# A change to a kernel

A Trainium2 kernel in Tile. Each change is traced through the code before it is run; then its result is given, and at the end why.

## The inputs

From the reference program:

~~~python
D_MODEL = 1024
BATCH = 1
SEQ = 512
DEPTH = 1
N_META = 16
D_RNN = 1280
RNN_BLOCK = 128
N_RNN_BLOCKS = D_RNN // RNN_BLOCK
RNN_CONV = 4
LRU_C = 8.0
RET_HEADS = 4
RET_DK = D_MODEL // RET_HEADS
RET_DV = 2 * RET_DK
RET_CHUNK = 128
ROPE_BASE = 10000.0
D_FF = 3 * D_MODEL
FFN_CONV = 3
EPS = 1e-6
IN_WIDTHS = (D_RNN, D_RNN, RET_HEADS * RET_DK, RET_HEADS * RET_DK,
             RET_HEADS * RET_DV, RET_HEADS * RET_DV, D_MODEL, D_MODEL)
D_IN = sum(IN_WIDTHS)
IN_SPLITS = tuple(sum(IN_WIDTHS[:i + 1]) for i in range(len(IN_WIDTHS) - 1))
kernel_name = 'hybrid_rglru_retention_convffn'
_drawn_inputs = setup_inputs
def setup_inputs(seed: int = 0) -> dict:
    key = jax.random.key(seed)
    ks = jax.random.split(key, 24)
    f32 = jnp.float32
    def nrm(k, shape, scale):
        return jax.random.normal(k, shape, f32) * scale
    u = jax.random.uniform(ks[10], (DEPTH, D_RNN), f32, 0.9, 0.999)
    a_base = u ** (1.0 / LRU_C)
    lru_lambda = jnp.log(a_base) - jnp.log1p(-a_base)
    return {
        'x': nrm(ks[0], (BATCH, SEQ, D_MODEL), 1.0),
        'meta_tokens': nrm(ks[1], (N_META, D_MODEL), 1.0),
        'norm_mix_g': 1.0 + nrm(ks[2], (DEPTH, D_MODEL), 0.01),
        'w_in': nrm(ks[3], (DEPTH, D_MODEL, D_IN), D_MODEL ** -0.5),
        'rnn_conv_w': nrm(ks[4], (DEPTH, RNN_CONV, D_RNN), RNN_CONV ** -0.5),
        'rnn_conv_b': nrm(ks[5], (DEPTH, D_RNN), 0.01),
        'rg_a_w': nrm(ks[6], (DEPTH, N_RNN_BLOCKS, RNN_BLOCK, RNN_BLOCK), RNN_BLOCK ** -0.5),
        'rg_a_b': nrm(ks[7], (DEPTH, D_RNN), 0.01),
        'rg_x_w': nrm(ks[8], (DEPTH, N_RNN_BLOCKS, RNN_BLOCK, RNN_BLOCK), RNN_BLOCK ** -0.5),
        'rg_x_b': nrm(ks[9], (DEPTH, D_RNN), 0.01),
        'lru_lambda': lru_lambda,
        'w_branch_rnn': nrm(ks[11], (DEPTH, D_RNN, D_MODEL), D_RNN ** -0.5),
        'w_branch_ret': nrm(ks[12], (DEPTH, RET_HEADS * RET_DV, D_MODEL), (RET_HEADS * RET_DV) ** -0.5),
        'w_out': nrm(ks[13], (DEPTH, D_MODEL, D_MODEL), D_MODEL ** -0.5),
        'norm_ffn_g': 1.0 + nrm(ks[14], (DEPTH, D_MODEL), 0.01),
        'w_up': nrm(ks[15], (DEPTH, D_MODEL, 2 * D_FF), D_MODEL ** -0.5),
        'ffn_conv_w': nrm(ks[16], (DEPTH, FFN_CONV, 2 * D_FF), FFN_CONV ** -0.5),
        'ffn_conv_b': nrm(ks[17], (DEPTH, 2 * D_FF), 0.01),
        'w_down': nrm(ks[18], (DEPTH, D_FF, D_MODEL), D_FF ** -0.5),
        'norm_final_g': 1.0 + nrm(ks[19], (D_MODEL,), 0.01),
    }
def setup_inputs(seed=0):
    import zlib
    import numpy as np
    out = dict(_drawn_inputs(seed))
    spreads = {}
    factors = {'norm_mix_g': 7.023,
     'rnn_conv_b': 3.202,
     'rg_a_b': 40.959,
     'rg_x_b': 33.898,
     'norm_ffn_g': 34.042,
     'ffn_conv_b': 33.389,
     'norm_final_g': 32.203}
    for name, (base, spread) in spreads.items():
        noise = np.random.default_rng([zlib.crc32(name.encode()), seed]).standard_normal(out[name].shape)
        drawn = base * np.exp(spread * noise) if base else spread * noise
        out[name] = __import__('jax').numpy.asarray(drawn.astype(out[name].dtype))
    for name, factor in factors.items():
        out[name] = (out[name] * factor).astype(out[name].dtype)
    return out
~~~

## The kernel

This version passes the check below.

~~~python
from contextlib import ExitStack
import concourse.bass as bass
import concourse.tile as tile
from concourse import mybir
from concourse.masks import make_identity
from concourse._compat import with_exitstack
F32 = mybir.dt.float32
F16 = mybir.dt.float16
AF = mybir.ActivationFunctionType
ORDERED = {mybir.EngineType.PE, mybir.EngineType.Activation, mybir.EngineType.DVE}
ALU = mybir.AluOpType
P = 128
T = 528
NM = 16
SEQ = 512
D = 1024
KD = D // P
DR = 1280
NR = DR // P
HEADS = 4
DFF = 3072
KF = DFF // P
T0 = NM - 2
TQ = T - T0
EPS = 1e-6
SW = 2.0 ** 8
S_XN = 4.0
S_XR = 4.0
S_QK = 4.0
S_S = 1.0
S_V = 4.0
S_OA = 1.0
S_OB = 4.0
S_MX = 1.0
S_X2 = 1.0
S_ACT = 2.0 ** -4
JB = [(b * P, min(P, T - b * P)) for b in range(5)]
I0 = [max(T0, j0) for j0, _ in JB]
SOFF = [0]
for _i0 in I0:
    SOFF.append(SOFF[-1] + T - _i0)
SC = SOFF[-1]
@with_exitstack
def hybrid_block_kernel(ctx, tc, x, meta, norm_mix_g, w_in, conv_w, conv_b, rg_a_w, rg_a_b,
                        rg_x_w, rg_x_b, lam, w_brnn, w_bret, w_out, norm_ffn_g, w_up,
                        fconv_w, fconv_b, w_down, norm_final_g, rope_t, decay_t, out):
    nc = tc.nc
    const = ctx.enter_context(tc.tile_pool(name="const", bufs=1))
    big = ctx.enter_context(tc.tile_pool(name="big", bufs=11))
    wraw = ctx.enter_context(tc.tile_pool(name="wraw", bufs=2))
    wsp = ctx.enter_context(tc.tile_pool(name="wsp", bufs=5))
    work = ctx.enter_context(tc.tile_pool(name="work", bufs=8))
    small = ctx.enter_context(tc.tile_pool(name="small", bufs=4))
    psum_scope = ExitStack()
    psum = psum_scope.enter_context(tc.tile_pool(name="psum", bufs=4, space=bass.MemoryType.PSUM))
    def bigt(shape, dtype, name):
        return big.tile(shape, dtype, name=name, tag="big")
    def wtile(name):
        return work.tile([P, T], F32, name=name, tag="w")
    def acc(name):
        return psum.tile([P, 2, 512], F32, name=name, tag="acc")
    def split(hi, lo, src, s):
        nc.scalar.activation(hi, src, AF.Copy, scale=s)
        nc.vector.scalar_tensor_tensor(lo, src, s, hi, op0=ALU.mult, op1=ALU.subtract)
    last_load = [None]
    def load(dst, src):
        if last_load[0] is None:
            last_load[0] = nc.sync.dma_start(dst, src)
        else:
            with tc.issue_after(last_load[0].ins):
                last_load[0] = nc.sync.dma_start(dst, src)
    def kmaj(w, k0, nk, c0, ncol):
        return w[k0 * P:(k0 + nk) * P, c0:c0 + ncol].rearrange("(k p) c -> p k c", p=P)
    units = []
    def unit(nk, ncol, parts):
        units.append((nk, ncol, parts))
        return len(units) - 1
    o_ur, o_ug, o_q, o_k, o_v, o_gr, o_ga, o_gb = 0, 1280, 2560, 3584, 4608, 6656, 8704, 9728
    u_ur = []
    for n in range(2):
        u_ur.append((unit(8, P, [(0, 0, kmaj(w_in, 0, 8, o_ur + P * n, P))]), 0))
    for i in range(1, 5):
        u = unit(8, 256, [(0, 0, kmaj(w_in, 0, 8, o_ur + 256 * i, 256))])
        u_ur += [(u, 0), (u, P)]
    u_q, u_k = [], []
    for h in range(HEADS):
        u_q.append(unit(8, 256, [(0, 0, kmaj(w_in, 0, 8, o_q + 256 * h, 256))]))
        u_k.append(unit(8, 256, [(0, 0, kmaj(w_in, 0, 8, o_k + 256 * h, 256))]))
    u_ug = [unit(8, 256, [(0, 0, kmaj(w_in, 0, 8, o_ug + 256 * i, 256))]) for i in range(5)]
    u_v, u_gr = {}, {}
    def add_v(h):
        u_v[h] = [unit(4, 512, [(0, 0, kmaj(w_in, 4 * a, 4, o_v + 512 * h, 512))]) for a in range(2)]
    def add_gr(h):
        u_gr[h] = [unit(8, 256, [(0, 0, kmaj(w_in, 0, 8, o_gr + 512 * h + 256 * a, 256))]) for a in range(2)]
    add_v(0)
    add_v(1)
    add_gr(0)
    add_v(2)
    add_gr(1)
    add_v(3)
    add_gr(2)
    add_gr(3)
    u_g, u_ba, u_bb = [], [], []
    for c in range(KD):
        u_g.append(unit(8, 256, [(0, 0, kmaj(w_in, 0, 8, o_ga + P * c, P)),
                                 (0, P, kmaj(w_in, 0, 8, o_gb + P * c, P))]))
        u_ba.append(unit(10, P, [(0, 0, kmaj(w_brnn, 0, 10, P * c, P))]))
        u_bb.append(unit(16, P, [(0, 0, kmaj(w_bret, 0, 16, P * c, P))]))
    u_out = [unit(2, 1024, [(0, 0, kmaj(w_out, 2 * a, 2, 0, 1024))]) for a in range(4)]
    u_up = []
    for j in range(12):
        u_up.append([unit(8, 256, [(0, 0, kmaj(w_up, 0, 8, a * DFF + 256 * j, 256))]) for a in range(2)])
    u_dn = [unit(2, 1024, [(0, 0, kmaj(w_down, 2 * a, 2, 0, 1024))]) for a in range(12)]
    wviews = []
    def unit_load(pieces=2):
        nk, ncol, parts = units[len(wviews)]
        raw = wraw.tile([P, 2048], F32, name="raw")
        wt = wsp.tile([P, 2, 2048], F16, name="wt")
        n = nk * ncol
        rv = raw[:, :n].rearrange("p (k c) -> p k c", k=nk)
        for k0, c0, ap in parts:
            load(rv[:, k0:k0 + ap.shape[1], c0:c0 + ap.shape[2]], ap)
        wviews.append([wt[:, a, :n].rearrange("p (k c) -> p k c", k=nk) for a in range(2)])
        hf = n // pieces
        def step(a):
            sl = slice(a * hf, (a + 1) * hf)
            return lambda: split(wt[:, 0, sl], wt[:, 1, sl], raw[:, sl], SW)
        return [step(a) for a in range(pieces)]
    def prefetch(upto):
        while len(wviews) < min(upto, len(units)):
            for step in unit_load():
                step()
    AHEAD = 3
    def get(u):
        prefetch(u + AHEAD)
        return wviews[u]
    eps_t = const.tile([P, 1], F32, name="eps_t")
    nc.vector.memset(eps_t, EPS)
    warm = const.tile([P, 1], F32, name="warm")
    nc.scalar.activation(warm, eps_t, AF.Sqrt)
    ident = const.tile([P, P], F32, name="ident")
    make_identity(nc, ident)
    ones = const.tile([P, P], F32, name="ones")
    nc.vector.memset(ones, 1.0)
    vt1 = const.tile([P, P], F32, name="vt1")
    vt2 = const.tile([P, 144], F32, name="vt2")
    xh = bigt([P, KD, T + 3], F16, "xh")
    xl = bigt([P, KD, T + 3], F16, "xl")
    nc.vector.memset(xh[:, :, 0:3], 0.0)
    nc.vector.memset(xl[:, :, 0:3], 0.0)
    gmix = bigt([P, D], F32, "gmix")
    def rms_scale(src, rows, name):
        junk = work.tile([P, D], F16, name="junk", tag="w")
        ss = small.tile([P, 1], F32, name="ss")
        nc.scalar.activation(junk[:rows], src, AF.Square, accum_out=ss[:rows])
        sd = small.tile([P, 1], F32, name="sd")
        nc.scalar.activation(sd[:rows], ss[:rows], AF.Sqrt, scale=1.0 / D, bias=eps_t[:rows])
        rs = small.tile([P, 1], F32, name="rs")
        nc.vector.reciprocal(rs[:rows], sd[:rows])
        return rs
    def norm_rows(src, rows, g_bc, xn):
        rs = rms_scale(src, rows, "n")
        for a in range(2):
            sl = slice(a * 512, (a + 1) * 512)
            nc.vector.scalar_tensor_tensor(xn[:rows, sl], src[:, sl], rs[:rows], g_bc[:rows, sl],
                                           op0=ALU.mult, op1=ALU.mult)
    def norm_transpose(rows, xhd, xld, s, xn):
        pt = acc("ptr")
        pv = pt.rearrange("p a (b c) -> p (a b) c", c=P)
        for a in range(2):
            for k in range(4 * a, 4 * a + 4):
                nc.tensor.transpose(pv[:, k, :rows], xn[:rows, k * P:(k + 1) * P], ident[:rows, :rows])
            sl = slice(4 * a, 4 * a + 4)
            split(xhd[:, sl], xld[:, sl], pv[:, sl, :rows], s)
    def norm_tile(src, rows, g_bc, xhd, xld, s, xn):
        norm_rows(src, rows, g_bc, xn)
        norm_transpose(rows, xhd, xld, s, xn)
    x2 = x.rearrange("o t d -> (o t) d")
    xin = []
    for i in range(2):
        xt = bigt([P, 2, D], F32, f"xin{i}")
        xin.append(xt)
    xmeta = bigt([P, D], F32, "xmeta")
    load(xin[0][:, 0], x2[0:P])
    load(gmix, norm_mix_g.partition_broadcast(P))
    load(xmeta[:NM], meta)
    load(xin[0][:, 1], x2[P:2 * P])
    wa_steps = unit_load()
    load(xin[1][:, 0], x2[2 * P:3 * P])
    wb_steps = unit_load()
    load(xin[1][:, 1], x2[3 * P:4 * P])
    xn_t = [bigt([P, 2, D], F32, f"xn{i}") for i in range(2)]
    def project(ps, wv, col, x_h, x_l, halves, nk, k0=0, start=True, stop=True):
        wh, wl = wv
        for k in range(nk):
            for a, (w_, x_) in enumerate(((wh, x_h), (wh, x_l), (wl, x_h))):
                for hf, (c0, n) in enumerate(halves):
                    nc.tensor.matmul(ps[:, hf, :n], w_[:, k, col:col + P], x_[:, k0 + k, c0:c0 + n],
                                     start=start and k == 0 and a == 0,
                                     stop=stop and k == nk - 1 and a == 2)
    XF = 3
    HR = [(0, 267), (264, 267)]
    HT = [(XF, 264), (XF + 264, 264)]
    HQ = [(XF + T0, 257), (XF + T0 + 257, 257)]
    def project_half(ps, wv, col, x_h, x_l, halves, hf):
        wh, wl = wv
        c0, n = halves[hf]
        for k in range(KD):
            for a, (w_, x_) in enumerate(((wh, x_h), (wh, x_l), (wl, x_h))):
                nc.tensor.matmul(ps[:, hf, :n], w_[:, k, col:col + P], x_[:, k, c0:c0 + n],
                                 start=k == 0 and a == 0, stop=k == KD - 1 and a == 2)
    early = {}
    def first_half(n):
        early[n] = ps = acc("ps")
        u, col = u_ur[n]
        project_half(ps, wviews[u], col, xh, xl, HR, 0)
    def xn_slot(i):
        return xn_t[(i + 1) % 2][:, ((i + 1) // 2) % 2]
    def first_rows(i):
        if i < 0:
            norm_rows(xmeta[:NM], NM, gmix, xn_t[0][:, 0])
        else:
            norm_rows(xin[i // 2][:, i % 2], P, gmix, xn_slot(i))
    def first_transpose(i):
        if i < 0:
            norm_transpose(NM, xh[:, :, 3:3 + NM], xl[:, :, 3:3 + NM], S_XN, xn_t[0][:, 0])
        else:
            c0 = 3 + NM + P * i
            norm_transpose(P, xh[:, :, c0:c0 + P], xl[:, :, c0:c0 + P], S_XN, xn_slot(i))
    with tc.manual_schedule(engines=ORDERED):
        first_rows(0)
        first_rows(-1)
        first_transpose(0)
        first_rows(1)
        first_transpose(-1)
        for step in wa_steps:
            step()
        first_transpose(1)
        first_rows(2)
        first_half(0)
        for step in wb_steps:
            step()
        first_transpose(2)
        first_rows(3)
        first_half(1)
        w1_steps = unit_load(4)
        for step in w1_steps[:2]:
            step()
        first_transpose(3)
        for step in w1_steps[2:]:
            step()
        first_half(2)
    v1 = work.tile([P, T], F32, name="v1", tag="w")
    v2 = work.tile([P, T], F32, name="v2", tag="w")
    nc.gpsimd.dma_start(v1[0:40, 0:P], conv_w.rearrange("j (n p) -> (j n) p", p=P))
    nc.gpsimd.dma_start(v1[40:50, 0:P], conv_b.rearrange("(n p) -> n p", p=P))
    nc.gpsimd.dma_start(v1[50:60, 0:P], rg_a_b.rearrange("(n p) -> n p", p=P))
    nc.gpsimd.dma_start(v1[60:70, 0:P], rg_x_b.rearrange("(n p) -> n p", p=P))
    nc.gpsimd.dma_start(v1[70:80, 0:P], lam.rearrange("(n p) -> n p", p=P))
    nc.gpsimd.dma_start(v1[80:128, 0:P], fconv_b.rearrange("(n p) -> n p", p=P))
    fcw = fconv_w.rearrange("j (n p) -> (j n) p", p=P)
    nc.gpsimd.dma_start(v2[:, 0:P], fcw[0:P])
    nc.gpsimd.dma_start(v2[0:16, P:2 * P], fcw[P:144])
    nc.gpsimd.dma_start(v2[16:24, P:2 * P], norm_ffn_g.rearrange("(n p) -> n p", p=P))
    pt = acc("ptr")
    nc.tensor.transpose(pt[:, 0, 0:P], v1[:, 0:P], ident)
    nc.tensor.transpose(pt[:, 0, P:2 * P], v2[:, 0:P], ident)
    nc.tensor.transpose(pt[:, 0, 2 * P:2 * P + 24], v2[0:24, P:2 * P], ident[0:24, 0:24])
    nc.vector.tensor_copy(vt1, pt[:, 0, 0:P])
    nc.vector.tensor_scalar_mul(vt2, pt[:, 0, P:P + 144], 1.0 / (SW * S_X2))
    gfT = const.tile([P, KD], F32, name="gfT")
    nc.vector.tensor_copy(gfT, pt[:, 0, 2 * P + 16:2 * P + 24])
    b_conv, b_a, b_x, b_ff = vt1[:, 40:50], vt1[:, 50:60], vt1[:, 60:70], vt1[:, 80:128]
    cwr = const.tile([P, 40], F32, name="cwr")
    nc.vector.tensor_scalar_mul(cwr, vt1[:, 0:40], 1.0 / (SW * S_XN))
    lv = vt1[:, 70:80]
    sp = const.tile([P, 8, NR], F32, name="sp")
    nc.vector.tensor_scalar(sp[:, 0], lv, -1.0, 0.0, op0=ALU.mult, op1=ALU.max)
    nc.scalar.activation(sp[:, 1], lv, AF.Abs)
    nc.scalar.activation(sp[:, 2], sp[:, 1], AF.Exp, scale=-1.0)
    nc.vector.tensor_scalar_add(sp[:, 3], sp[:, 2], 2.0)
    nc.vector.reciprocal(sp[:, 4], sp[:, 3])
    nc.vector.tensor_mul(sp[:, 4], sp[:, 4], sp[:, 2])
    nc.vector.tensor_mul(sp[:, 5], sp[:, 4], sp[:, 4])
    nc.vector.memset(sp[:, 6], 1.0 / 15.0)
    for m in (13, 11, 9, 7, 5, 3, 1):
        nc.vector.tensor_mul(sp[:, 6], sp[:, 6], sp[:, 5])
        nc.vector.tensor_scalar_add(sp[:, 6], sp[:, 6], 1.0 / m)
    nc.vector.tensor_mul(sp[:, 6], sp[:, 6], sp[:, 4])
    nc.vector.scalar_tensor_tensor(sp[:, 7], sp[:, 6], 2.0, sp[:, 0], op0=ALU.mult, op1=ALU.add)
    cneg = const.tile([P, NR], F32, name="cneg")
    cpos = const.tile([P, NR], F32, name="cpos")
    nc.vector.tensor_scalar_mul(cneg, sp[:, 7], -8.0)
    nc.vector.tensor_scalar_mul(cpos, sp[:, 7], 8.0)
    half_r = [bigt([P, 5, T], F32, f"r{i}") for i in range(2)]
    half_t = [bigt([P, 5, T], F32, f"t{i}") for i in range(2)]
    half_x = [bigt([P, 5, T], F32, f"xr{i}") for i in range(2)]
    def part(hv, n):
        return hv[n // 5][:, n % 5]
    gw = {}
    for nm, src in (("a", rg_a_w), ("x", rg_x_w)):
        raw = wraw.tile([P, 2048], F32, name="raw")
        wt = const.tile([P, 2, NR, P], F16, name="gw" + nm)
        rv = raw[:, :DR].rearrange("p (n j) -> p n j", n=NR)
        load(rv, src.rearrange("n i j -> i n j"))
        for a in range(2):
            sl = slice(5 * a, 5 * a + 5)
            split(wt[:, 0, sl], wt[:, 1, sl], rv[:, sl], SW)
        gw[nm] = wt
    xr_split = {}
    def rnn_conv(n):
        if n in early:
            ps = early.pop(n)
            u, col = u_ur[n]
            project_half(ps, wviews[u], col, xh, xl, HR, 1)
        else:
            ps = acc("ps")
            u, col = u_ur[n]
            project(ps, get(u), col, xh, xl, HR, KD)
        xr = part(half_x, n)
        xv = xr.rearrange("p (a b) -> p a b", a=2)
        nc.scalar.activation(xv, ps[:, :, 3:267], AF.Identity, scale=cwr[:, 30 + n:31 + n], bias=b_conv[:, n:n + 1])
        for j in (2, 1, 0):
            nc.vector.scalar_tensor_tensor(xv, ps[:, :, j:j + 264], cwr[:, 10 * j + n:10 * j + n + 1], xv,
                                           op0=ALU.mult, op1=ALU.add)
        xs = work.tile([P, 2, 1, T], F16, name="xs", tag="w")
        split(xs[:, 0, 0], xs[:, 1, 0], xr, S_XR)
        xr_split[n] = xs
    def rnn_gates(n):
        xs = xr_split.pop(n)
        xr = part(half_x, n)
        for nm, bias, dst in (("a", b_a, part(half_r, n)), ("x", b_x, None)):
            ps = acc("ps")
            wv = [gw[nm][:, a, n:n + 1] for a in range(2)]
            project(ps, wv, 0, xs[:, 0], xs[:, 1], [(0, 264), (264, 264)], 1)
            if dst is None:
                dst = wtile("gi")
            nc.scalar.activation(dst.rearrange("p (a b) -> p a b", a=2), ps[:, :, :264], AF.Sigmoid,
                                 scale=1.0 / (SW * S_XR), bias=bias[:, n:n + 1])
            if nm == "x":
                nc.vector.tensor_mul(xr, xr, dst)
    def rnn_decay(n):
        r, t = part(half_r, n), part(half_t, n)
        nc.scalar.activation(t, r, AF.Tanh, scale=cpos[:, n:n + 1])
        nc.scalar.activation(r, r, AF.Exp, scale=cneg[:, n:n + 1])
        a2 = wtile("a2")
        nc.vector.tensor_mul(a2, r, r)
        nc.vector.scalar_tensor_tensor(t, a2, 1.0, t, op0=ALU.add, op1=ALU.mult)
    def rnn_scan(n):
        r, t, xr = part(half_r, n), part(half_t, n), part(half_x, n)
        nc.scalar.activation(t, t, AF.Sqrt)
        nc.vector.tensor_mul(t, t, xr)
        nc.vector.tensor_tensor_scan(xr, r, t, 0.0, op0=ALU.mult, op1=ALU.add)
    for n in range(NR):
        rnn_conv(n)
        if n > 0:
            rnn_gates(n - 1)
    rope = bigt([P, 2, T], F32, "rope")
    nc.sync.dma_start(rope, rope_t.rearrange("a p t -> p a t"))
    qk = []
    def rotary(u, dst, halves, n, c0, s):
        wv = get(u)
        pp = []
        for m in range(2):
            ps = acc("ps")
            project(ps, wv, m * P, xh, xl, halves, KD)
            pp.append(ps)
        nh = n // 2
        cs = rope[:, 0, c0:c0 + n].rearrange("p (a b) -> p a b", a=2)
        sn = rope[:, 1, c0:c0 + n].rearrange("p (a b) -> p a b", a=2)
        for m in range(2):
            t1, t2 = wtile("t1"), wtile("t2")
            v1_ = t1[:, :n].rearrange("p (a b) -> p a b", a=2)
            v2_ = t2[:, :n].rearrange("p (a b) -> p a b", a=2)
            nc.vector.tensor_mul(v1_, pp[m][:, :, :nh], cs)
            nc.vector.tensor_mul(v2_, pp[1 - m][:, :, :nh], sn)
            nc.vector.tensor_tensor(t1[:, :n], t1[:, :n], t2[:, :n], op=ALU.subtract if m == 0 else ALU.add)
            split(dst[:, m, 0, :n], dst[:, m, 1, :n], t1[:, :n], s)
    for h in range(HEADS):
        t = bigt([P, 2, 2, 2, T], F16, f"qk{h}")
        qk.append(t)
        rotary(u_q[h], t[:, 0], HQ, TQ, T0, S_QK / (SW * S_XN))
        if h == 0:
            rnn_gates(NR - 1)
            for n in range(NR):
                rnn_decay(n)
        rotary(u_k[h], t[:, 1], HT, T, 0, S_QK / 16.0 / (SW * S_XN))
        if h == 1:
            for n in range(NR):
                rnn_scan(n)
    oah = bigt([P, NR, TQ], F16, "oah")
    oal = bigt([P, NR, TQ], F16, "oal")
    for n in range(NR):
        ps = acc("ps")
        project(ps, get(u_ug[n // 2]), (n % 2) * P, xh, xl, HQ, KD)
        g = wtile("g")
        nc.scalar.activation(g[:, :TQ].rearrange("p (a b) -> p a b", a=2), ps[:, :, :257], AF.Gelu_apprx_tanh,
                             scale=1.0 / (SW * S_XN))
        nc.vector.tensor_mul(g[:, :TQ], g[:, :TQ], part(half_x, n)[:, T0:])
        split(oah[:, n], oal[:, n], g[:, :TQ], S_OA)
    dec = bigt([P, HEADS, T + NM], F32, "dec")
    nc.sync.dma_start(dec, decay_t.rearrange("h p t -> p h t"))
    sc = []
    def scores(h):
        if h % 2 == 0:
            st2 = bigt([P, 2, 2, SC], F16, f"sc{h}")
            sc.extend([st2[:, 0], st2[:, 1]])
        st = sc[h]
        q, k = qk[h][:, 0], qk[h][:, 1]
        krep = work.tile([P, 2, 2, P], F16, name="krep", tag="w")
        for m in range(2):
            nc.vector.tensor_copy(krep[:, m].rearrange("p a (r t) -> p a r t", t=NM),
                                  k[:, m, :, None, T - NM:T].broadcast_to([P, 2, P // NM, NM]))
        def group(pieces):
            ps = acc("ps")
            for bank, b, c0, n in pieces:
                j0 = JB[b][0]
                i = 0
                for m in range(2):
                    for kk, qq in ((0, 0), (0, 1), (1, 0)):
                        kv = k[:, m, kk, j0:j0 + P] if b < 4 else krep[:, m, kk]
                        nc.tensor.matmul(ps[:, bank, :n], kv,
                                         q[:, m, qq, I0[b] - T0 + c0:I0[b] - T0 + c0 + n],
                                         start=i == 0, stop=i == 5)
                        i += 1
            for bank, b, c0, n in pieces:
                dc = I0[b] - JB[b][0] + c0 if b < 4 else T
                f = wtile("sf")
                nc.vector.scalar_tensor_tensor(f[:, :n], ps[:, bank, :n], S_S / (S_QK * S_QK),
                                               dec[:, h, dc:dc + n], op0=ALU.mult, op1=ALU.mult)
                o = SOFF[b] + c0
                split(st[:, 0, o:o + n], st[:, 1, o:o + n], f[:, :n], 1.0)
        group([(0, 0, 0, 257), (1, 0, 257, 257)])
        group([(0, 1, 0, T - I0[1]), (1, 2, 0, T - I0[2])])
        group([(0, 3, 0, T - I0[3]), (1, 4, 0, T - I0[4])])
    for h in range(HEADS):
        scores(h)
    xlast = const.tile([P, KD, 2, NM], F16, name="xlast")
    nc.vector.tensor_copy(xlast[:, :, 0], xh[:, :, XF + T - NM:XF + T])
    nc.vector.tensor_copy(xlast[:, :, 1], xl[:, :, XF + T - NM:XF + T])
    vv, oraw, rstd, ob = {}, {}, {}, {}
    def values(h):
        vt = bigt([P, 2, 5, 512], F16, f"v{h}")
        wa, wb = get(u_v[h][0]), get(u_v[h][1])
        for b, (j0, nb) in enumerate(JB):
            if b % 2 == 0:
                ps = acc("ps")
            pb = ps[:, b % 2]
            i = 0
            if b == 4:
                for r, wr in enumerate((wa, wb)):
                    for a in range(2):
                        for g in range(4):
                            m = 2 * NM if a == 0 else NM
                            xs = xlast[:, 4 * r + g].rearrange("p a t -> p (a t)")
                            nc.tensor.matmul(pb[32 * g:32 * g + m], xs[:, :m], wr[a][:, g],
                                             start=r == 0 and a == 0, stop=r == 1 and a == 1,
                                             tile_position=(0, 32 * g))
                split(vt[:, 0, b], vt[:, 1, b], pb, S_V / (SW * S_XN))
                continue
            for k in range(KD):
                w_h, w_l = (wa if k < 4 else wb)
                for x_, w_ in ((xh, w_h), (xh, w_l), (xl, w_h)):
                    nc.tensor.matmul(pb, x_[:, k, XF + j0:XF + j0 + nb], w_[:, k % 4], start=i == 0, stop=i == 23)
                    i += 1
            split(vt[:, 0, b], vt[:, 1, b], pb, S_V / (SW * S_XN))
        vv[h] = vt
    def retention_out(h):
        vt, st = vv.pop(h), sc[h]
        ot = bigt([P, 4, TQ], F32, f"or{h}")
        ssum = wtile("ssum")
        for d in range(4):
            ps = acc("ps")
            for hf in range(2):
                lo_i, hi_i = T0 + 257 * hf, T0 + 257 * (hf + 1)
                todo = []
                for b in range(5):
                    s0 = max(I0[b], lo_i)
                    if s0 < hi_i:
                        for va, sa in ((0, 0), (0, 1), (1, 0)):
                            todo.append((b, s0, va, sa))
                for i, (b, s0, va, sa) in enumerate(todo):
                    o = SOFF[b] + s0 - I0[b]
                    nc.tensor.matmul(ps[:, hf, s0 - lo_i:257], vt[:, va, b, d * P:(d + 1) * P],
                                     st[:, sa, o:o + hi_i - s0], start=i == 0, stop=i == len(todo) - 1)
            un = 1.0 / (S_V * S_S)
            pv = ps[:, :, :257]
            nc.vector.tensor_scalar_mul(ot[:, d].rearrange("p (a b) -> p a b", a=2), pv, un)
            sq = ssum if d == 0 else wtile("sq")
            nc.scalar.activation(sq[:, :TQ].rearrange("p (a b) -> p a b", a=2), pv, AF.Square, scale=un)
            if d > 0:
                nc.vector.tensor_add(ssum[:, :TQ], ssum[:, :TQ], sq[:, :TQ])
        oraw[h], rstd[h] = ot, ssum
    def head_norm(h):
        ssum = rstd[h]
        ps = acc("ps")
        for hf in range(2):
            nc.tensor.matmul(ps[:, hf, :257], ones, ssum[:, hf * 257:(hf + 1) * 257], start=True, stop=True)
        rt = work.tile([P, T], F32, name="rt", tag="rt", bufs=2)
        nc.scalar.activation(rt[:, :TQ].rearrange("p (a b) -> p a b", a=2), ps[:, :, :257], AF.Sqrt,
                             scale=1.0 / 512.0, bias=eps_t)
        nc.vector.reciprocal(rt[:, :TQ], rt[:, :TQ])
        rstd[h] = rt
    def gated(h):
        ot = oraw.pop(h)
        obt = bigt([P, 2, 4, TQ], F16, f"ob{h}")
        for d in range(4):
            ps = acc("ps")
            project(ps, get(u_gr[h][d // 2]), (d % 2) * P, xh, xl, HQ, KD)
            if d == 0:
                head_norm(h)
                rt = rstd.pop(h)
            nc.vector.tensor_mul(ot[:, d], ot[:, d], rt[:, :TQ])
            g = wtile("g")
            nc.scalar.activation(g[:, :TQ].rearrange("p (a b) -> p a b", a=2), ps[:, :, :257], AF.Silu,
                                 scale=1.0 / (SW * S_XN))
            nc.vector.tensor_mul(g[:, :TQ], g[:, :TQ], ot[:, d])
            split(obt[:, 0, d], obt[:, 1, d], g[:, :TQ], S_OB)
        ob[h] = obt
    values(0)
    values(1)
    retention_out(0)
    gated(0)
    values(2)
    retention_out(1)
    gated(1)
    values(3)
    retention_out(2)
    gated(2)
    retention_out(3)
    gated(3)
    mx = [bigt([P, 4, 2, TQ], F16, f"mx{i}") for i in range(2)]
    HH = [(0, 257), (257, 257)]
    for c in range(KD):
        wg = get(u_g[c])
        sg = []
        for m in range(2):
            ps = acc("ps")
            project(ps, wg, m * P, xh, xl, HQ, KD)
            s = wtile("sg")
            nc.scalar.activation(s[:, :TQ].rearrange("p (a b) -> p a b", a=2), ps[:, :, :257], AF.Sigmoid,
                                 scale=1.0 / (SW * S_XN))
            sg.append(s[:, :TQ].rearrange("p (a b) -> p a b", a=2))
        ps = acc("ps")
        project(ps, get(u_ba[c]), 0, oah, oal, HH, NR)
        nc.vector.scalar_tensor_tensor(sg[0], ps[:, :, :257], 1.0 / (SW * S_OA), sg[0], op0=ALU.mult, op1=ALU.mult)
        ps = acc("ps")
        wb = get(u_bb[c])
        for h in range(HEADS):
            wv = [w_[:, 4 * h:4 * h + 4] for w_ in wb]
            project(ps, wv, 0, ob[h][:, 0], ob[h][:, 1], HH, 4, start=h == 0, stop=h == HEADS - 1)
        nc.vector.scalar_tensor_tensor(sg[1], ps[:, :, :257], 1.0 / (SW * S_OB), sg[1], op0=ALU.mult, op1=ALU.mult)
        nc.vector.tensor_add(sg[0], sg[0], sg[1])
        mv = [mx[c // 4][:, c % 4, a].rearrange("p (a b) -> p a b", a=2) for a in range(2)]
        split(mv[0], mv[1], sg[0], S_MX)
    x2h = bigt([P, KD, TQ], F16, "x2h")
    x2l = bigt([P, KD, TQ], F16, "x2l")
    gffn = bigt([P, 2, D], F32, "gffn")
    nc.sync.dma_start(gffn[:, 0], norm_ffn_g.partition_broadcast(P))
    nc.sync.dma_start(gffn[:, 1], norm_final_g.partition_broadcast(P))
    h2p = [bigt([P, 2, D], F32, f"h2{i}") for i in range(2)]
    h2 = [h2p[i // 2][:, i % 2] for i in range(4)]
    for i in range(4):
        nc.sync.dma_start(h2[i], x2[i * P:(i + 1) * P])
    halo_x = bigt([P, D], F32, "halo_x")
    nc.sync.dma_start(halo_x[0:2], meta[NM - 2:NM])
    wo = [get(u) for u in u_out]
    def halo_norm():
        ps = acc("ps")
        for c in range(KD):
            nc.tensor.transpose(ps[:, 1, 2 * c:2 * c + 2], halo_x[0:2, c * P:(c + 1) * P], ident[0:2, 0:2])
        for c in range(KD):
            pv = ps[:, 0, 4 * c:4 * c + 4]
            for k in range(KD):
                mk = mx[k // 4][:, k % 4]
                w_h, w_l = wo[k // 2]
                cs = slice(c * P, (c + 1) * P)
                nc.tensor.matmul(pv, w_h[:, k % 2, cs], mk[:, :, 0:2], start=k == 0, stop=False)
                nc.tensor.matmul(pv[:, 0:2], w_l[:, k % 2, cs], mk[:, 0, 0:2], start=False, stop=k == KD - 1)
        hs = small.tile([P, 4, KD, 2], F32, name="hs", bufs=1)
        po = ps[:, 0, :4 * KD].rearrange("p (c a t) -> p c a t", a=2, t=2)
        nc.vector.tensor_copy(hs[:, 0], ps[:, 1, :2 * KD].rearrange("p (c t) -> p c t", t=2))
        for a in range(2):
            nc.vector.scalar_tensor_tensor(hs[:, 0], po[:, :, a], 1.0 / (SW * S_MX), hs[:, 0],
                                           op0=ALU.mult, op1=ALU.add)
        nc.vector.tensor_mul(hs[:, 1], hs[:, 0], hs[:, 0])
        return hs
    def halo_finish(hs):
        ps = acc("ps")
        nc.tensor.matmul(ps[:, 0, :2 * KD], ones, hs[:, 1].rearrange("p c t -> p (c t)"), start=True, stop=True)
        ss = small.tile([P, 3, 2], F32, name="hss", bufs=1)
        nc.vector.reduce_sum(ss[:, 0], ps[:, 0, :2 * KD].rearrange("p (c t) -> p t c", t=2),
                             axis=mybir.AxisListType.X)
        nc.scalar.activation(ss[:, 1], ss[:, 0], AF.Sqrt, scale=1.0 / D, bias=eps_t)
        nc.vector.reciprocal(ss[:, 2], ss[:, 1])
        for t in range(2):
            nc.vector.scalar_tensor_tensor(hs[:, 2, :, t], hs[:, 0, :, t], ss[:, 2, t:t + 1], gfT,
                                           op0=ALU.mult, op1=ALU.mult)
        split(x2h[:, :, 0:2], x2l[:, :, 0:2], hs[:, 2], S_X2)
    def out_proj(i):
        ps = acc("ps")
        c0 = 2 + P * i
        for n in range(2):
            j = 0
            for k in range(KD):
                w_h, w_l = wo[k // 2]
                mk = mx[k // 4][:, k % 4]
                for a, w_ in ((0, w_h), (0, w_l), (1, w_h)):
                    nc.tensor.matmul(ps[:, n], mk[:, a, c0:c0 + P], w_[:, k % 2, n * 512:(n + 1) * 512],
                                     start=j == 0, stop=j == 23)
                    j += 1
        hv = h2[i].rearrange("p (a b) -> p a b", a=2)
        nc.vector.scalar_tensor_tensor(hv, ps, 1.0 / (SW * S_MX), hv, op0=ALU.mult, op1=ALU.add)
        xn = xn2_t[i // 2][:, i % 2]
        with tc.high_priority():
            norm_rows(h2[i], P, gffn[:, 0], xn)
        return xn
    def out_norm(i, xn):
        c0 = 2 + P * i
        norm_transpose(P, x2h[:, :, c0:c0 + P], x2l[:, :, c0:c0 + P], S_X2, xn)
    xn2_t = [bigt([P, 2, D], F32, f"xo{i}") for i in range(2)]
    xns = [out_proj(0)]
    hs = halo_norm()
    for i in range(1, 4):
        xns.append(out_proj(i))
        out_norm(i - 1, xns[i - 1])
        if i == 1:
            halo_finish(hs)
    HU = [(0, 258), (256, 258)]
    acts = []
    early = {}
    for ch, (wv, col) in enumerate(((get(u_up[0][0]), 0), (wviews[u_up[0][0]], P), (get(u_up[0][1]), 0))):
        early[ch if ch < 2 else KF] = ps = acc("ps")
        project_half(ps, wv, col, x2h, x2l, HU, 0)
    with tc.high_priority():
        out_norm(3, xns[3])
    def up_conv(wv, col, ch):
        if ch in early:
            ps = early.pop(ch)
            project_half(ps, wv, col, x2h, x2l, HU, 1)
        else:
            ps = acc("ps")
            project(ps, wv, col, x2h, x2l, HU, KD)
        cv = work.tile([P, T], F32, name="cv", tag="w")
        vv_ = cv[:, :SEQ].rearrange("p (a b) -> p a b", a=2)
        nc.scalar.activation(vv_, ps[:, :, 2:258], AF.Identity, scale=vt2[:, 96 + ch:97 + ch], bias=b_ff[:, ch:ch + 1])
        for j in (1, 0):
            nc.vector.scalar_tensor_tensor(vv_, ps[:, :, j:j + 256], vt2[:, 48 * j + ch:48 * j + ch + 1], vv_,
                                           op0=ALU.mult, op1=ALU.add)
        return cv
    for j in range(12):
        wg, wu = get(u_up[j][0]), get(u_up[j][1])
        gates = []
        for m in range(2):
            cv = up_conv(wg, m * P, 2 * j + m)
            nc.scalar.activation(cv[:, :SEQ], cv[:, :SEQ], AF.Gelu_apprx_tanh)
            gates.append(cv)
        for m in range(2):
            f = 2 * j + m
            if f % 5 == 0:
                acts.append(bigt([P, 2, 5, SEQ], F16, f"act{f}"))
            cv = up_conv(wu, m * P, KF + f)
            nc.vector.tensor_mul(cv[:, :SEQ], cv[:, :SEQ], gates[m][:, :SEQ])
            split(acts[-1][:, 0, f % 5], acts[-1][:, 1, f % 5], cv[:, :SEQ], S_ACT)
    psum_scope.close()
    psum = ctx.enter_context(tc.tile_pool(name="psum_d", bufs=8, space=bass.MemoryType.PSUM, reuse_waits="tile"))
    pd = [[psum.tile([P, 512], F32, name="pd", tag="pd") for _ in range(2)] for _ in range(4)]
    def down(tt, k, only=None):
        w_h, w_l = wviews[u_dn[k // 2]]
        a = acts[k // 5]
        for va, w_ in ((0, w_h), (0, w_l), (1, w_h)):
            for n in (range(2) if only is None else (only,)):
                nc.tensor.matmul(pd[tt][n], a[:, va, k % 5, tt * P:(tt + 1) * P],
                                 w_[:, k % 2, n * 512:(n + 1) * 512],
                                 start=k == 0 and va == 0 and w_ is w_h, stop=k == KF - 1 and va == 1)
    KT = 18
    for k in range(KT):
        get(u_dn[k // 2])
        for tt in range(4):
            down(tt, k)
    for k in range(KT, KF):
        get(u_dn[k // 2])
    o2 = out.rearrange("o t d -> (o t) d")
    inv_d = 1.0 / D
    for tt in range(4):
        last = tt == 3
        for n in range(2):
            for k in range(KT, KF):
                down(tt, k, n)
            ht = h2[tt]
            sl = slice(n * 512, (n + 1) * 512)
            nc.vector.scalar_tensor_tensor(ht[:, sl], pd[tt][n], 1.0 / (SW * S_ACT), ht[:, sl],
                                           op0=ALU.mult, op1=ALU.add)
            junk = work.tile([P, 512], F32, name="junk", tag="w")
            ss = small.tile([P, 1], F32, name=f"ss{n}")
            nc.scalar.activation(junk, ht[:, sl], AF.Square, accum_out=ss)
            if n == 0:
                part0 = small.tile([P, 1], F32, name="part0")
                nc.vector.tensor_scalar(part0, ss, inv_d, EPS, op0=ALU.mult, op1=ALU.add)
        sd = small.tile([P, 1], F32, name="sd")
        nc.scalar.activation(sd, ss, AF.Sqrt, scale=inv_d, bias=part0)
        rs = small.tile([P, 1], F32, name="rs")
        nc.vector.reciprocal(rs, sd)
        for n in range(2):
            sl = slice(n * 512, (n + 1) * 512)
            nc.vector.scalar_tensor_tensor(h2[tt][:, sl], h2[tt][:, sl], rs, gffn[:, 1, sl],
                                           op0=ALU.mult, op1=ALU.mult)
            if last:
                nc.sync.dma_start(o2[tt * P:(tt + 1) * P, sl], h2[tt][:, sl])
        if not last:
            nc.sync.dma_start(o2[tt * P:(tt + 1) * P], h2[tt])
_INS = ['x', 'meta_tokens', 'norm_mix_g', 'w_in', 'rnn_conv_w', 'rnn_conv_b', 'rg_a_w', 'rg_a_b',
        'rg_x_w', 'rg_x_b', 'lru_lambda', 'w_branch_rnn', 'w_branch_ret', 'w_out', 'norm_ffn_g',
        'w_up', 'ffn_conv_w', 'ffn_conv_b', 'w_down', 'norm_final_g']
def _tables():
    import numpy as np
    half = P
    f = np.float32
    inv = (f(1.0) / (f(10000.0) ** np.linspace(0.0, 1.0, half, dtype=f))).astype(f)
    ang = (np.arange(T, dtype=f)[:, None] * inv[None, :]).astype(f)
    rope = np.stack([np.cos(ang.astype(np.float64)).T, np.sin(ang.astype(np.float64)).T]).astype(f)
    logg = np.log1p(-(2.0 ** (-5.0 - np.arange(HEADS))))
    c = np.arange(T)[None, :] - np.arange(P)[:, None]
    c = np.concatenate([c, np.arange(NM)[None, :] - (np.arange(P) % NM)[:, None]], axis=1)
    dec = np.stack([np.where(c >= 0, np.exp(logg[h] * np.maximum(c, 0)), 0.0) for h in range(HEADS)]).astype(f)
    return np.ascontiguousarray(rope), np.ascontiguousarray(dec)
def kernel(**inputs):
    import numpy as np
    import concourse.bacc as bacc
    from concourse.bass_utils import run_bass_kernel_spmd
    nc = bacc.Bacc("TRN2", target_bir_lowering=False, num_devices=1)
    arrays, args = {}, []
    def add(name, a):
        a = np.ascontiguousarray(a)
        arrays[name] = a
        args.append(nc.dram_tensor(name, a.shape, mybir.dt.from_np(a.dtype), kind="ExternalInput").ap())
    for name in _INS:
        a = np.asarray(inputs[name])
        if name not in ('x', 'meta_tokens', 'norm_final_g'):
            a = a[0]
        add(f"in_{name}", a)
    rope, dec = _tables()
    add("rope", rope)
    add("decay", dec)
    args.append(nc.dram_tensor("out", (1, SEQ, D), F32, kind="ExternalOutput").ap())
    with tile.TileContext(nc) as tc:
        hybrid_block_kernel(tc, *args)
    r = run_bass_kernel_spmd(nc, [arrays], core_ids=[0])
    return r.results[0]["out"]
~~~

## The check

Each version is built for the chip and then run in the instruction-level simulator with its race detector on. The run must end, and the outputs must be finite and agree with the reference within bounds. A version can fail by a data race, a semaphore race, a deadlock, NaN or inf, wrong values, a read of memory that it has not written, or a refusal by the build. The simulator fills memory that was never written with NaN and refuses most reads of bytes that still belong to an earlier tile. Tile gives a tile its slot at its first write; tiles of one tag take their slots in the order in which the code first writes them, while other ready work may be reordered; a deadlock over slots is found when the kernel is built.

## Change 1, to the kernel above

~~~diff
--- before.py
+++ after.py
@@ -52,7 +52,10 @@
     work = ctx.enter_context(tc.tile_pool(name="work", bufs=8))
     small = ctx.enter_context(tc.tile_pool(name="small", bufs=4))
     psum_scope = ExitStack()
-    psum = psum_scope.enter_context(tc.tile_pool(name="psum", bufs=4, space=bass.MemoryType.PSUM))
+    psum = psum_scope.enter_context(tc.tile_pool(name="psum", bufs=3, space=bass.MemoryType.PSUM))
+    psum1 = psum_scope.enter_context(tc.tile_pool(name="psum1", bufs=2, space=bass.MemoryType.PSUM))
+    def bank(name):
+        return psum1.tile([P, 512], F32, name=name, tag="bank")
     def bigt(shape, dtype, name):
         return big.tile(shape, dtype, name=name, tag="big")
     def wtile(name):
@@ -165,13 +168,13 @@
             nc.vector.scalar_tensor_tensor(xn[:rows, sl], src[:, sl], rs[:rows], g_bc[:rows, sl],
                                            op0=ALU.mult, op1=ALU.mult)
     def norm_transpose(rows, xhd, xld, s, xn):
-        pt = acc("ptr")
-        pv = pt.rearrange("p a (b c) -> p (a b) c", c=P)
         for a in range(2):
-            for k in range(4 * a, 4 * a + 4):
-                nc.tensor.transpose(pv[:, k, :rows], xn[:rows, k * P:(k + 1) * P], ident[:rows, :rows])
+            pv = bank("ptr").rearrange("p (b c) -> p b c", c=P)
+            for k in range(4):
+                c0 = (4 * a + k) * P
+                nc.tensor.transpose(pv[:, k, :rows], xn[:rows, c0:c0 + P], ident[:rows, :rows])
             sl = slice(4 * a, 4 * a + 4)
-            split(xhd[:, sl], xld[:, sl], pv[:, sl, :rows], s)
+            split(xhd[:, sl], xld[:, sl], pv[:, :, :rows], s)
     def norm_tile(src, rows, g_bc, xhd, xld, s, xn):
         norm_rows(src, rows, g_bc, xn)
         norm_transpose(rows, xhd, xld, s, xn)
@@ -262,14 +265,14 @@
     nc.gpsimd.dma_start(v2[:, 0:P], fcw[0:P])
     nc.gpsimd.dma_start(v2[0:16, P:2 * P], fcw[P:144])
     nc.gpsimd.dma_start(v2[16:24, P:2 * P], norm_ffn_g.rearrange("(n p) -> n p", p=P))
-    pt = acc("ptr")
-    nc.tensor.transpose(pt[:, 0, 0:P], v1[:, 0:P], ident)
-    nc.tensor.transpose(pt[:, 0, P:2 * P], v2[:, 0:P], ident)
-    nc.tensor.transpose(pt[:, 0, 2 * P:2 * P + 24], v2[0:24, P:2 * P], ident[0:24, 0:24])
-    nc.vector.tensor_copy(vt1, pt[:, 0, 0:P])
-    nc.vector.tensor_scalar_mul(vt2, pt[:, 0, P:P + 144], 1.0 / (SW * S_X2))
+    pt = bank("ptv")
+    nc.tensor.transpose(pt[:, 0:P], v1[:, 0:P], ident)
+    nc.tensor.transpose(pt[:, P:2 * P], v2[:, 0:P], ident)
+    nc.tensor.transpose(pt[:, 2 * P:2 * P + 24], v2[0:24, P:2 * P], ident[0:24, 0:24])
+    nc.vector.tensor_copy(vt1, pt[:, 0:P])
+    nc.vector.tensor_scalar_mul(vt2, pt[:, P:P + 144], 1.0 / (SW * S_X2))
     gfT = const.tile([P, KD], F32, name="gfT")
-    nc.vector.tensor_copy(gfT, pt[:, 0, 2 * P + 16:2 * P + 24])
+    nc.vector.tensor_copy(gfT, pt[:, 2 * P + 16:2 * P + 24])
     b_conv, b_a, b_x, b_ff = vt1[:, 40:50], vt1[:, 50:60], vt1[:, 60:70], vt1[:, 80:128]
     cwr = const.tile([P, 40], F32, name="cwr")
     nc.vector.tensor_scalar_mul(cwr, vt1[:, 0:40], 1.0 / (SW * S_XN))
@@ -443,9 +446,7 @@
         vt = bigt([P, 2, 5, 512], F16, f"v{h}")
         wa, wb = get(u_v[h][0]), get(u_v[h][1])
         for b, (j0, nb) in enumerate(JB):
-            if b % 2 == 0:
-                ps = acc("ps")
-            pb = ps[:, b % 2]
+            pb = bank("pv")
             i = 0
             if b == 4:
                 for r, wr in enumerate((wa, wb)):
~~~

### Trace

1. The hunks, in order.
 - Pools: `psum` drops from `bufs=4` to `bufs=3` (tag `acc`, `[P, 2, 512]` F32). A new `psum1` has `bufs=2`, tag `bank`, `[P, 512]` F32, and a helper `bank(name)`.
 - `norm_transpose`: one two-bank `acc("ptr")` becomes two `bank("ptr")` tiles, one per `a`, with local index `k` in 0..3 and source column `c0`.
 - Parameter transposes: `acc("ptr")` with `pt[:, 0, ...]` becomes `bank("ptv")` with `pt[:, ...]`.
 - `values`: `ps[:, b % 2]` of a shared acc becomes a `bank("pv")` per `b`.

2. Space. One `acc` tile is 2*512*4 = 4096 bytes per partition, two banks; three make 6 banks. One `bank` tile is 2048 bytes; two make 2 banks. The total is 8 banks, 16384 bytes, and the Trainium skill's PSUM page gives 8 banks of 2 KiB per partition. It fits exactly. SBUF is untouched.

3. Names. Does `bank` clash with the loop variable in `for bank, b, c0, n in pieces:`? Those loops are inside `def group(pieces)`, so that name is local to `group`, and `ps[:, bank, :n]` still sees an integer. Nothing in the outer body rebinds `bank`. In `values`, `ps` is no longer assigned; the remaining lines use only `pb` (`nc.tensor.matmul(pb, ...)`, `split(vt[:, 0, b], vt[:, 1, b], pb, ...)`). `pt` of the parameter block is read only down to `gfT`. Closed.

4. `norm_transpose`, indices. For a=0, k=0..3, `c0` is 0, 128, 256, 384; for a=1 it is 512, 640, 768, 896. These are the old `k * P` for k=0..7. `pv` is `[128, 4, 128]`; `pv[:, k, :rows]` receives the transpose of `xn[:rows, c0:c0 + P]`, shape `[128, rows]`. `split(xhd[:, sl], xld[:, sl], pv[:, :, :rows], s)` reads all four written blocks into `sl` = 0:4, then 4:8. For the meta rows, rows=16: output `[128, 4, 16]`, input `[128, 4, 16]`, only written columns read. Operands are legal: TensorE writes PSUM, ScalarE and VectorE read it, and `scalar_tensor_tensor` has one PSUM input with `hi` in SBUF.

5. Does a later transpose's start flag in the same bank spoil an earlier one? The PSUM page says such a flag clears the bits of the bank, not its data, and that four 128x128 transposes packed into one bank are fine because nothing accumulates. Each new tile holds exactly four. Closed.

6. Parameter block. Columns 0:128, 128:256 and 256:280 are written by three transposes, 1120 bytes of a 2048-byte bank. Reads: `pt[:, 0:P]`; `pt[:, P:P + 144]`, columns 128..271; `pt[:, 2 * P + 16:2 * P + 24]`, columns 272..279. Every read column is written, and they are the old bank-0 offsets with the index removed. Closed.

7. `values`. For b=0, `pb` is a whole `[128, 512]` tile; 24 matmuls run, i=0 with start and i=23 with stop. For b=4, four column groups write `pb[32*g:32*g+m]` with m=32 for a=0 and m=16 for a=1. With start only at r=0, a=0, all 32 rows of every quadrant are first overwritten, so the full-tile split reads written rows. Does one group's start clear another's bits? The zero region is bank by written quadrant, and g picks the quadrant, so the groups are independent. All four have row position 0 and K=128, so the warning about different row tiles in one bank does not apply. Bare tiles as operands: `pd[tt][n]` and `ps` in `out_proj` are used the same way, and the shape here is a plain two-dimensional one. Closed.

8. Would three acc slots deadlock in the opening block? `first_half(0)`, `(1)`, `(2)` each take `early[n] = ps = acc("ps")` and keep it until `rnn_conv(n)`: three live of three. What asks for an acc in between? `first_transpose` and the parameter block both call `bank` now. `rnn_conv(0)` pops its held tile and asks for no new one. `rnn_conv(1)` does the same; then `rnn_gates(0)` needs one acc at a time with only early[2] held, so two are live. `rnn_conv(2)` releases the last. `rnn_conv(3)` and on: one live. Peak three. Closed.

9. The manual order with two bank slots. PE order: T(0) a=0 takes slot 0, a=1 slot 1; T(-1) a=0 needs slot 0, whose readers are the splits of T(0) a=0. Those splits stand earlier in the code on ACT and DVE than anything depending on T(-1). `first_rows(1)`, issued between, depends on loads and on `xn_slot(1)` = `xn_t[0][:, 1]`, not on T(-1). `first_rows(3)` overwrites `xn_t[0][:, 0]` after T(-1) is issued. Every wait points backwards in code. No cycle.

10. Other places with live accs. `rotary` holds two `pp` tiles. `gated` at d=0 holds the projection and the `head_norm` tile: two. `scores.group`, `retention_out` and the mix loop (each `ps` consumed before the next needs to live): one. `halo_norm` finishes reading its tile in code before `out_proj(1)`, and `halo_finish` takes a new one.

11. FFN start. The `early` loop holds three accs (channels 0, 1, KF), all slots. Next is `out_norm(3, xns[3])`, which now takes two bank tiles, so acc is not asked for. `up_conv` 0, 1 and KF+0 use the held tiles: j=0 runs gates 0 and 1, then KF, before KF+1 requests a fresh acc. At that point all three are past their last readers. The second-half matmuls need x2 columns 256..513, including tile 3 from `out_norm(3)`, which depends only on banks whose older readers are `out_norm(2)`. No cycle.

12. Could `values(2)` run ahead on the separate tag and block? It could fill two banks while `split` waits for the `vt` slot in `big`. That slot depends on older code, `gated` and `retention_out`, which use acc, `work` and weights, never a bank. Slots of each tag go in code order, so the older work keeps what it needs. Closed.

13. Reuse by `psum_d`. `psum_scope.close()` closes both pools, and eight one-bank tiles take the 8 banks. Old slots were already larger than a `pd` tile. The last bank users are the splits of `out_norm(3)`, which feed x2h/x2l and hence every activation used by `down`; the last acc readers are the conv steps that feed `acts`. The internals of `reuse_waits="tile"` are not printed; nothing in the printed lines differs in kind beyond a second old pool.

14. Weighing. Shapes, columns, bank total and live counts all close. A tight place is the three held accs at the FFN start, closed by `pv = bank("ptr")...` in `norm_transpose`, which takes `out_norm(3)` off the acc tag, and by KF+1 being the first new request. The remaining doubt is the hand-over of two pools to `psum_d`. The forecast is a pass.

Verdict before the run: it passes the check (chance of passing: 90 in 100).

### Result

The version passed the check.

## Why change 1 passed

A near version deadlocked:

~~~text
DeadlockException: Deadlock detected!
Tile ptr_337 (needed by I-338, InstMatmult from kernel.py::269) is waiting for a slot of tag 'acc' of pool 'psum' (bufs=3); all of that tag's slots are held by ps_198, ps_250, ps_300.
Tile wt_925 (needed by I-927, InstActivation from kernel.py::66) is waiting for a slot of tag 'wt' (without tag= or offset=, a tile's tag is its name) of pool 'wsp' (bufs=5); all of that tag's slots are held by wt_276, wt_527, wt_534, wt_615, wt_770.
[cut]
~~~

From that version to this one:

~~~diff
--- before.py
+++ after.py
@@ -266,12 +266,12 @@
     nc.gpsimd.dma_start(v2[0:16, P:2 * P], fcw[P:144])
     nc.gpsimd.dma_start(v2[16:24, P:2 * P], norm_ffn_g.rearrange("(n p) -> n p", p=P))
-    pt = acc("ptr")
-    nc.tensor.transpose(pt[:, 0, 0:P], v1[:, 0:P], ident)
-    nc.tensor.transpose(pt[:, 0, P:2 * P], v2[:, 0:P], ident)
-    nc.tensor.transpose(pt[:, 0, 2 * P:2 * P + 24], v2[0:24, P:2 * P], ident[0:24, 0:24])
-    nc.vector.tensor_copy(vt1, pt[:, 0, 0:P])
-    nc.vector.tensor_scalar_mul(vt2, pt[:, 0, P:P + 144], 1.0 / (SW * S_X2))
+    pt = bank("ptv")
+    nc.tensor.transpose(pt[:, 0:P], v1[:, 0:P], ident)
+    nc.tensor.transpose(pt[:, P:2 * P], v2[:, 0:P], ident)
+    nc.tensor.transpose(pt[:, 2 * P:2 * P + 24], v2[0:24, P:2 * P], ident[0:24, 0:24])
+    nc.vector.tensor_copy(vt1, pt[:, 0:P])
+    nc.vector.tensor_scalar_mul(vt2, pt[:, P:P + 144], 1.0 / (SW * S_X2))
     gfT = const.tile([P, KD], F32, name="gfT")
-    nc.vector.tensor_copy(gfT, pt[:, 0, 2 * P + 16:2 * P + 24])
+    nc.vector.tensor_copy(gfT, pt[:, 2 * P + 16:2 * P + 24])
     b_conv, b_a, b_x, b_ff = vt1[:, 40:50], vt1[:, 50:60], vt1[:, 60:70], vt1[:, 80:128]
     cwr = const.tile([P, 40], F32, name="cwr")
~~~

With `bufs=3`, the riskiest place is the opening. `first_half(0)`, `first_half(1)` and `first_half(2)` each take an `acc` tile and keep it in `early` until `rnn_conv(n)`. Those three fill the tag.

The release depends on the parameter block. `rnn_conv` reads its tile with `scale=cwr[:, 30 + n:31 + n], bias=b_conv[:, n:n + 1]`. Both come from `vt1`, which is copied from `pt`. A `pt` in the `acc` tag would therefore need a slot that can be freed only after `pt` has been read.

`pt = bank("ptv")` breaks that circle: `pt` takes a slot of `psum1`, whose earlier tiles are freed by the splits of `norm_transpose`.

The near version still had `pt = acc("ptr")`. Its message says `ptr_337` waits for tag `acc` (bufs=3) while `ps_198`, `ps_250` and `ps_300` hold all slots; these are likely the three `early` tiles. The stalled `wt_925` is likely a consequence: the matmuls that would free the held weight tiles need `acc` tiles that come after `pt`.

The unchanged kernel had a fourth `acc` slot for `pt`. The deciding rule, that a tile waits while all slots of its tag are held, comes from the message; the circle comes from the code. The 6 + 2 banks fill the eight that the Trainium skill's PSUM page gives.

On a chip. No chip run of this version is shown, and a pass in the simulator leaves that open.

The trace in hindsight. Step 8 decided it: three live of three, and the parameter block "call[s] `bank` now". It did not trace the link from `cwr` and `b_conv` through `vt1` to `pt`, which makes the fourth request fatal.

Step 13 is false: "Old slots were already larger than a `pd` tile". A `bank` slot is 512 * 4 = 2048 bytes, equal to a `pd` tile; only the `acc` slots, at 4096, are larger.

Step 11 is false: `out_norm(3)` "depends only on banks". It also reads `xns[3]`, made by `norm_rows` after the `acc` tile of `out_proj(3)`; that work is older, so no cycle follows.

Step 13 rested on the unprinted internals of `reuse_waits="tile"`. The pass settles that hand-over for the checker, and the bank slot order of steps 9 and 12.

To carry over. When a PSUM tag loses a slot, count the tiles held across later code, and check whether any new tile of that tag is needed, even through constants such as scales and biases, before a held one can be released.
